# A change to a kernel

A Trainium2 kernel in raw Bass. Each change is traced through the code before it is run; then its result is given, and at the end why.

## The inputs

From the reference program:

~~~python
D_MODEL = 1024
BATCH = 1
SEQ = 256
DEPTH = 2
N_A = DEPTH // 2
N_B = DEPTH - N_A
N_DENSE = (DEPTH + 1) // 2
N_MOE = DEPTH // 2
GLA_HEADS = 4
GLA_DK = D_MODEL // 2 // GLA_HEADS
GLA_DV = D_MODEL // GLA_HEADS
GLA_QK = GLA_HEADS * GLA_DK
GLA_V = GLA_HEADS * GLA_DV
GLA_GATE_RANK = 16
GLA_GATE_NORM = 16.0
GLA_CHUNK = 64
GLA_IN = 2 * GLA_QK + GLA_V + GLA_GATE_RANK + GLA_V
SB_HEADS = 8
SB_HEAD_DIM = D_MODEL // SB_HEADS
SB_BLOCK = 128
FFN_DIM = 2816
N_EXPERTS = 8
TOP_K = 2
EXPERT_DIM = 3584
RMS_EPS = 1e-6
HEAD_DIM = 64
A_HEADS = 16
A_WIDTH = A_HEADS * HEAD_DIM
DILATED_PAIRS = ((128, 1), (512, 4), (2048, 16))
B_HEADS = D_MODEL // (2 * HEAD_DIM)
B_QK_WIDTH = 2 * B_HEADS * HEAD_DIM
B_V_DIM = 2 * HEAD_DIM
B_WIDTH = B_HEADS * B_V_DIM
IN_WIDTHS = (A_WIDTH, A_WIDTH, A_WIDTH, A_WIDTH,
             B_QK_WIDTH, B_QK_WIDTH, B_WIDTH, B_WIDTH,
             D_MODEL, D_MODEL)
IN_TOTAL = sum(IN_WIDTHS)
ROPE_THETA = 500000.0
ROPE_DIM = HEAD_DIM // 4
def setup_inputs(seed=0):
    out = dict(first_inputs(seed))
    for name, value in second_inputs(seed + 1).items():
        if name != "x":
            out[name + "_2"] = value
    return out
def setup_inputs(seed=0):
    import zlib
    import numpy as np
    out = dict(_drawn_inputs(seed))
    spreads = {}
    factors = {'norm_w_2': 3.996, 'lambda_k1_2': 3.127, 'subln_w_2': 8.0}
    for name, (base, spread) in spreads.items():
        noise = np.random.default_rng([zlib.crc32(name.encode()), seed]).standard_normal(out[name].shape)
        drawn = base * np.exp(spread * noise) if base else spread * noise
        out[name] = jnp.asarray(drawn.astype(out[name].dtype))
    for name, factor in factors.items():
        out[name] = (out[name] * factor).astype(out[name].dtype)
    return out
~~~

## The kernel

This version passes the check below. Parts that the changes do not touch are left out, as marked.

~~~python
import math
from contextlib import ExitStack, nullcontext
import concourse.bass as bass
from concourse import mybir
F32 = mybir.dt.float32
F32R = mybir.dt.float32r
I32 = mybir.dt.int32
ALU = mybir.AluOpType
ACT = mybir.ActivationFunctionType
AX = mybir.AxisListType.X
P = 128
D = 1024
S = 256
TT = S // P
KC = D // P
# ... lines 16 to 18 left out
GLA_QK, GLA_V = GLA_H * GLA_DK, GLA_H * GLA_DV
# ... lines 20 to 29 left out
A_H, A_HD = 16, 64
B_H, B_HD = 8, 64
NEG = -1e30
SLOT = 4 * 512
SPLIT = 3
LINE = 512
FIRST, SECOND = slice(0, SLOT // 2), slice(SLOT // 2, SLOT)
RING, RING_WIDE = 2, 4
MOE_RING = 7
G_ATTN0, G_FFN0, G_KV, G_ATTN1, G_FFN1, G_HY0, G_HY1 = (KC * i for i in range(7))
G_BGATE = 7 * KC
G_HEAD = G_BGATE + GLA_H
# ... lines 42 to 51 left out
def room(ctx, nc, name, shape, dt=F32):
# ... lines 53 to 59 left out
        self.sem = ctx.enter_context(nc.semaphore(name))
        self.base = 0
    def at(self, n):
        return self.base + n
    def close(self, n):
        self.base += n
class Sems:
    def __init__(self, K, names):
        self.of = {}
# ... lines 69 to 75 left out
    def at(self, name, n):
        return self.of[name].at(n)
    def close(self, **counts):
        for name, n in counts.items():
            self.of[name].close(n)
class Stream:
    def __init__(self, nc, ctx, prefix, high, low):
        self.nc, self.ctx, self.prefix, self.high, self.low = nc, ctx, prefix, high, low
        self.rounded = ctx.enter_context(nc.semaphore(prefix + "rounded"))
# ... lines 85 to 87 left out
        self.used = ctx.enter_context(nc.semaphore(prefix + "used"))
        self.landing = {}
        self.landed = {}
        self.last = {}
        self.tiles = []
        self.parts = {}
        self.issued = 0
        self.cursor = {"act": 0, "dve": 0}
        self.taken = 0
        self.slot = 0
        self.first_half = None
    def sem(self, slot):
        if slot not in self.landing:
            self.landing[slot] = self.ctx.enter_context(self.nc.semaphore(f"{self.prefix}landed_{slot}"))
            self.landed[slot] = 0
        return self.landing[slot]
# ... lines 104 to 108 left out
        parts = parts_of(memory)
        self.parts[n] = (parts, self.last[name] + 1 if name in self.last else 0)
        self.last[name] = n
# ... lines 112 to 117 left out
        (dst, src), = self.parts.pop(0)[0]
# ... lines 119 to 131 left out
    def round_tile(self, act, place, memory, landed, value, before, first_half=None):
# ... lines 133 to 159 left out
    def operand(self, place, cols):
        return self.high[:, place, cols], self.low[:, place, cols]
# ... lines 162 to 167 left out
def build(nc, I, out, stop=None, cap=CAP):
    with ExitStack() as ctx:
        K = Core()
        K.nc, K.I, K.ctx, K.cap = nc, I, ctx, cap
        K.block = ctx.enter_context(nc.Block())
        def sb(name, shape, dt=F32):
            return room(ctx, nc, name, shape, dt)
        K.h = sb("h", [P, TT, D])
        K.xT = (sb("xT_high", [P, KC, S], F32R), sb("xT_low", [P, KC, S], F32R))
        K.xn = sb("xn", [P, TT, D])
        K.ring = sb("ring", [P, RING, SLOT])
        high, low = sb("w_high", [P, SPLIT, SLOT], F32R), sb("w_low", [P, SPLIT, SLOT], F32R)
        K.consts = sb("consts_sb", [P, N_CONST])
        K.gains = sb("gains_sb", [P, N_GAINS])
        K.stat, K.sums, K.sums2 = sb("stat", [P, 4, TT]), sb("sums", [P, 2, TT]), sb("sums_again", [P, 2, TT])
        K.rstd, K.rstd1 = sb("rstd", [P, TT]), sb("rstd_first", [P, TT])
        K.bank = [ctx.enter_context(nc.psum_tensor(f"bank{i}", [P, 512], F32)) for i in range(8)]
        K.W = Stream(nc, ctx, "w_", high, low)
        K.s_x00, K.s_x01, K.s_half, K.s_x1, K.s_ident, K.s_consts, K.s_out = (ctx.enter_context(nc.semaphore(n)) for n in ("x_loaded_00", "x_loaded_01", "first_half_landed", "x_loaded_1", "ident_loaded", "consts_loaded", "out_stored"))
        K.mm, K.evac_act, K.evac_dve = (Sem(nc, ctx, n) for n in ("matmul", "evac_act", "evac_dve"))
        K.norm = {n: Sem(nc, ctx, n) for n in ("sumsq", "var", "std", "rstd", "xT_psum", "xT_high", "xT_low", "rowed", "sumsq2", "chain_norm", "std2",
                                               "h_scaled", "scaled_first", "scaled")}
        K.norm["chain"] = K.norm["chain_norm"]
        K.wr = tuple(sb("route_w_" + n, [P, KC, N_EXPERTS], F32R) for n in ("high", "low"))
        K.s_wr_high, K.s_wr_low = (ctx.enter_context(nc.semaphore("route_w_" + n)) for n in ("rounded", "rest"))
        K.gains_twice = sb("gains_twice", [P, KC])
        K.s_twice = ctx.enter_context(nc.semaphore("gains_twice"))
        K.w_router = sb("w_router", [P, KC, N_EXPERTS])
        K.s_router = ctx.enter_context(nc.semaphore("moe_router_loaded"))
        K.s_rows = ctx.enter_context(nc.semaphore("rows_loaded"))
        K.row_of_norm, K.row_last = sb("row_of_norm", [P, D]), sb("row_last", [P, D])
        K.lam_in = sb("lam_in", [P, 2, 4, B_HD])
        K.sems = {}
# ... lines 201 to 205 left out
        K.hy = K.sems
        K.const = lambda name: K.consts[:, C_AT[name][0]:C_AT[name][0] + C_AT[name][1]]
        K.ident = K.const("ident")
        K.slots = [(i, K.ring[:, i, :]) for i in range(RING)]
        before_hybrid = ctx.enter_context(ExitStack())
        wide = room(before_hybrid, nc, "ring_wide", [P, RING_WIDE - RING, SLOT], F32)
        K.slots_wide = K.slots + [(RING + i, wide[:, i, :]) for i in range(RING_WIDE - RING)]
        plan_weights(K)
        load_inputs(K)
        turn = gla(K, start_turn(K))
        with ExitStack() as shared:
# ... lines 217 to 219 left out
            turn = stick_breaking(K, turn)
        turn = moe(K, turn)
        before_hybrid.close()
        turn = hybrid(K, 0, turn)
# ... lines 224 to 228 left out
        def _(act):
            act.dma_start(K.ident, K.I["consts"][:, 0:P]).then_inc(K.s_ident, 16)
            act.dma_start(K.gains[:], K.I["gains"]).then_inc(K.s_ident, 16)
# ... lines 232 to 247 left out
def start_turn(K):
    turn = Turn(K, [(K.gains[:, G_ATTN0:G_ATTN0 + KC], K.xT)], ((4, 5), (6, 7)), lambda n, t: (K.s_x1 if n else (K.s_x00, K.s_x01)[t], 16))
    with nullcontext(K.block) as block:
        @block.tensor
        def _(pe):
            pe.wait_ge(K.s_ident, 32)
            turn.pe(pe, 0)
# ... lines 255 to 262 left out
        def _(dve):
            dve.wait_ge(K.s_ident, 32)
            K.nc.vector.tensor_tensor(K.gains_twice[:], K.gains[:, G_LAST:G_LAST + KC], K.gains[:, G_HY0:G_HY0 + KC], ALU.mult).then_inc(K.s_twice, 1)
            turn.dve(dve, 0)
            K.W.prepare(dve, "dve", 1)
    return turn
def store(K, out):
    with nullcontext(K.block) as block:
        @block.sync
        def _(sync):
            dst = out.rearrange("b (t p) d -> p (b t) d", p=P)
            for n, t in ((0, 0), (0, 1), (1, 0), (1, 1)):
                cols = slice(512 * n, 512 * (n + 1))
                sync.wait_ge(K.norm["scaled" if t else "scaled_first"].sem, n + 1)
                sync.dma_start(dst[:, t, cols], K.h[:, t, cols]).then_inc(K.s_out, 16)
            sync.wait_ge(K.s_out, 64)
def tile_parts(src):
    return lambda dst: [(dst, src)]
def plan_proj(K, name, n, slots, head=False, given=0):
    at = list(range(K.W.taken, K.W.taken + given))
    at += [K.W.plan(slots, tile_parts(K.I[name][2 * j + half])) for j, half in tile_order(n, head)[given:]]
    return at[::2]
def step_order(n):
    order = [("guA", 0), ("guB", 0)]
# ... lines 287 to 300 stand in the diff
def wait_projected_before(K, eng, beside):
    eng.wait_ge(K.evac_act.sem, beside.act_before)
    eng.wait_ge(K.evac_dve.sem, beside.dve_before)
class Turn:
    def __init__(self, K, targets, banks, ready):
        self.K, self.targets, self.banks, self.ready, self.nt = K, targets, banks, ready, len(targets)
        self.base = {}
        for name, n in (("sumsq", 4), ("var", 1), ("std", 1), ("rstd", 1), ("xT_psum", 4), ("xT_high", 4 * self.nt), ("xT_low", 4 * self.nt)):
            sem = K.norm[name]
            self.base[name] = sem.base
            sem.close(n)
    def wait(self, eng, name, n):
        eng.wait_ge(self.K.norm[name].sem, self.base[name] + n)
    def part(self, n, j, t):
        return 2 * self.nt * n + 2 * j + t + 1
    def operand(self, eng, n, t, j=0):
        self.wait(eng, "xT_low", self.part(n, j, t))
    def scaled(self, eng):
        self.wait(eng, "rstd", 1)
    def pe(self, pe, n):
        K = self.K
# ... lines 322 to 329 left out
    def act(self, act, n):
        K = self.K
        for j, (_, dst) in enumerate(self.targets):
            for t in range(TT):
# ... lines 334 to 337 left out
                for c in range(4):
                    last = K.nc.scalar.activation(self.piece(dst[0], n, t, c), K.bank[self.banks[n][t]][:, c * P:(c + 1) * P], ACT.Copy,
                                                  scale=self.gain(j, n, c))
                last.then_inc(K.norm["xT_high"].sem, 1)
    def dve(self, dve, n):
        K = self.K
        for j, (_, dst) in enumerate(self.targets):
# ... lines 345 to 351 left out
    def squares(self, act, n):
        K = self.K
# ... lines 354 to 357 left out
    def act_rest(self, act):
        self.root(act)
    def dve_rest(self, dve):
        self.inverse(dve)
    def late(self, dve):
        pass
    def total(self, dve):
        self.wait(dve, "sumsq", 4)
        self.K.nc.vector.scalar_tensor_tensor(out=self.K.stat[:, 0, :], in0=self.K.sums[:, 0, :], scalar=EPS * D, in1=self.K.sums[:, 1, :],
                                              op0=ALU.add, op1=ALU.add).then_inc(self.K.norm["var"].sem, 1)
# ... lines 368 to 372 left out
        self.K.nc.vector.reciprocal(self.K.rstd[:], self.K.stat[:, 1, :]).then_inc(self.K.norm["rstd"].sem, 1)
# ... lines 374 to 381 left out
        K = self.K
# ... lines 383 to 386 left out
    def total(self, dve):
        self.times_row(dve, 1, (0,))
        Turn.total(self, dve)
    def scale_first(self, act):
        K = self.K
# ... lines 392 to 396 left out
        K = self.K
        self.wait(dve, "rowed", 2)
        K.nc.vector.tensor_scalar(K.h[:, 1, 0:512], K.h[:, 1, 0:512], K.rstd[:, 1:2], None, ALU.mult).then_inc(K.norm["scaled"].sem, 1)
        K.nc.vector.scalar_tensor_tensor(out=K.h[:, 1, 512:D], in0=K.h[:, 1, 512:D], scalar=K.rstd[:, 1:2], in1=self.row[:, 512:D],
                                         op0=ALU.mult, op1=ALU.mult).then_inc(K.norm["scaled"].sem, 1)
# ... lines 402 to 410 left out
        K = self.K
# ... lines 412 to 417 left out
        K = self.K
# ... lines 419 to 423 left out
        K, n = self.K, 0
# ... lines 425 to 440 left out
        K = self.K
# ... lines 442 to 444 left out
        K.nc.vector.tensor_tensor(K.rstd[:], K.stat[:, 3, :], K.rstd1[:], ALU.mult).then_inc(K.norm["rstd"].sem, 1)
    def act_rest(self, act):
        self.root(act)
        self.squares_again(act, 0)
        self.squares_again(act, 1)
        self.root_again(act)
    def dve_rest(self, dve):
        self.times_row(dve, 0)
        self.times_row(dve, 1)
        self.inverse(dve)
        self.inverse_again(dve)
# ... lines 456 to 458 left out
        K = self.K
# ... lines 460 to 463 left out
def tile_order(n, head):
    first = [(0, 0), (1, 0), (0, 1), (1, 1)] if head else [(0, 0), (0, 1), (1, 0), (1, 1)]
    return first + [(j, half) for j in range(2, n) for half in range(2)]
def project(K, blocks, lhs, dst=None, head=None, tail=None, lhs_ready=(), target=lambda j: 0):
    nc, W = K.nc, K.W
    n, first = len(blocks), W.taken
    assert blocks[0] == first
    W.taken += 2 * n
    lhs = lhs if isinstance(lhs, list) else [lhs] * n
    add = dst is None
    if add:
        assert n == 2
        dst = lambda j, t: K.h[:, t, 512 * j:512 * (j + 1)]
    order = tile_order(n, head)
    with nullcontext(K.block) as block:
        @block.sync
        def _(sync):
            W.issue(sync)
# ... lines 482 to 548 left out
def added(K):
    base = (K.evac_act.base, K.evac_dve.base)
    return lambda n, t: ((K.evac_dve if t else K.evac_act).sem, base[t] + n + 1)
# ... lines 552 to 556 left out
        last = matmul3(nc, bank[:], tuple(x[:, kk, t * P:(t + 1) * P] for x in lhs), W.operand(place, slice(k * 512, (k + 1) * 512)),
                       start=(kk == 0), stop=(kk == KC - 1))
    return last
def transposes(nc, K, bank, srcs, width=P):
    for j, src in enumerate(srcs):
        last = nc.tensor.transpose(bank[:, j * width:(j + 1) * width], src, K.ident)
    return last
def gla(K, head):
    nc, W, B = K.nc, K.W, K.bank
    first, first_out = K.t_gla[0], K.t_gla_out[0]
    order = tile_order(6, True)
    assert first == W.taken == 0 and first_out == 12
    W.taken += 16
    with ExitStack() as ctx:
        def sb(name, shape):
            return room(ctx, nc, name, shape, F32)
        def sem(name):
            return K.ctx.enter_context(nc.semaphore(name))
        U = sb("gla_u", [P, TT, 2 * GLA_QK + 2 * GLA_V])
# ... lines 576 to 598 left out
        flat = lambda x: x[:].rearrange("p h s -> p (h s)")
# ... lines 600 to 603 left out
        ev = Sems(K, ("w_lr_high", "w_lr_low", "diag", "rows_psum", "rows", "lr", "lrT", "sigmoid", "z", "ln", "b", "exp", "end", "endexp", "qk_turned", "qd", "turned", "pT", "score", "masked", "values_out", "state", "silu",
                      "values", "squared", "head_var", "head_std", "yb", "ogT", "oT_high", "merged", "chain_b", "chain", "out"))
# ... lines 606 to 616 left out
        def projected(eng, j):
            eng.wait_ge(K.evac_act.sem, in_act + j + 1)
            eng.wait_ge(K.evac_dve.sem, in_dve + j + 1)
        with nullcontext(K.block) as block:
# ... lines 621 to 763 left out
            def _(act):
# ... lines 765 to 770 left out
                def tiles(upto):
                    W.prepare(act, "act", upto)
                def block_out(j):
                    act.wait_ge(K.mm.sem, K.mm.at(j + 1))
                    nc.scalar.activation(U[:, 0, 512 * j:512 * (j + 1)], B[(2 * j) % 4][:], ACT.Copy, scale=K.rstd[:, 0:1]).then_inc(K.evac_act.sem, 1)
# ... lines 776 to 778 left out
                def squares(g, t):
                    act.wait_ge(ev["values"], ev.at("values", out_index(g, t)))
                    for hd in heads(g):
                        nc.scalar.activation(K.xn[:, t, hd * GLA_DV:(hd + 1) * GLA_DV], pair(B[O_BANK[g, t]])[:, hd % 2, :], ACT.Square,
                                             accum_out=stat_at(0, g, t, hd % 2)).then_inc(ev["squared"], 1)
# ... lines 784 to 786 left out
                def silu(g):
# ... lines 788 to 790 left out
                def y_high(g, t):
                    act.wait_ge(ev["ogT"], ev.at("ogT", out_index(g, t)))
                    act.wait_ge(W.used, 11 + g)
                    for c in range(2):
                        ins = nc.scalar.activation(K.xT[0][:, 4 * g + c:4 * g + 4:2, t * P:(t + 1) * P], quad(B[YT_BANK[g, t]])[:, c:4:2, :], ACT.Copy,
                                                   scale=K.gains[:, G_HEAD + c:G_HEAD + c + 1])
# ... lines 797 to 810 left out
                nc.scalar.activation(rows[:], B[5][0:GLA_RANK, 0:S], ACT.Copy).then_inc(ev["rows"], 1)
# ... lines 812 to 814 left out
                then(nc.scalar.activation(flat(ab), flat(ab), ACT.Exp, scale=-1.0))
                nc.scalar.activation(flat(ab), flat(ab), ACT.Ln, bias=1.0).then_inc(ev["ln"], 1)
                tiles(8)
                block_out(2)
                tiles(9)
                act.wait_ge(ev["b"], ev.at("b", 1))
                nc.scalar.activation(flat(eb), flat(ab), ACT.Exp, scale=1.0 / GATE_NORM).then_inc(ev["exp"], 1)
# ... lines 822 to 830 stand in the diff
                squares(0, 0)
                block_out(4)
                squares(0, 1)
                tiles(13)
                root(0)
                silu(0)
                squares(1, 0)
# ... lines 838 to 851 left out
            def _(dve):
# ... lines 853 to 858 left out
                def tiles(upto):
                    W.prepare(dve, "dve", upto)
                def block_out(j):
                    dve.wait_ge(W.used, order.index((j, 1)) + 1)
                    nc.vector.tensor_scalar(U[:, 1, 512 * j:512 * (j + 1)], B[(2 * j + 1) % 4][:], K.rstd[:, 1:2], None, ALU.mult).then_inc(K.evac_dve.sem, 1)
# ... lines 864 to 934 left out
                nc.vector.tensor_tensor_scan(flat(ab), reset[:], flat(za), 0.0, ALU.mult, ALU.add).then_inc(ev["b"], 1)
                dve.wait_ge(ev["b"], ev.at("b", 1))
                ch = lambda x: flat(x).rearrange("p (n c) -> p n c", c=GLA_C)
                nc.vector.tensor_tensor(ch(za), ch(ab)[:, :, GLA_C - 1:GLA_C].broadcast_to([P, GLA_H * N_CHUNK, GLA_C]), ch(ab),
                                        ALU.subtract).then_inc(ev["end"], 1)
                block_out(2)
                tiles(9)
                for g in range(2):
                    dve.wait_ge(ev["qk_turned"], ev.at("qk_turned", 2 * g + 1))
                    dve.wait_ge(ev["exp"], ev.at("exp", 1))
                    nc.vector.scalar_tensor_tensor(out=two(qd, g), in0=B[4 + 2 * g][:], scalar=GLA_DK ** -0.5, in1=two(eb, g),
                                                   op0=ALU.mult, op1=ALU.mult).then_inc(ev["qd"], 1)
                for g in range(2):
                    dve.wait_ge(ev["qk_turned"], ev.at("qk_turned", 2 * g + 2))
                    dve.wait_ge(ev["exp"], ev.at("exp", 2))
                    nc.vector.tensor_tensor(two(ki, g), B[5 + 2 * g][:], two(enb, g), ALU.mult).then_inc(ev["qd"], 1)
# ... lines 951 to 959 stand in the diff
                tiles(11)
                next_state(1, 0)
                next_state(1, 1)
                next_state(0, 2)
                tiles(12)
                block_out(4)
# ... lines 966 to 980 left out
                add(0, 1)
                tail.dve(dve, 0)
                add(1, 0)
                add(1, 1)
# ... lines 985 to 991 stand in the diff
    nc, W, B = K.nc, K.W, K.bank
    N, first = FFN_STEPS, W.taken
    W.taken += 3 * N
    number = K.t_ffn
    with ExitStack() as ctx:
# ... lines 997 to 1001 left out
        tail = Turn(K, [(K.gains[:, G_KV:G_KV + KC], K.xT), (K.gains[:, G_ATTN1:G_ATTN1 + KC], K.xq)], ((4, 5), (6, 7)),
                    lambda n, t: (f["added"], first_added + 2 * n + t + 1))
        with nullcontext(K.block) as block:
            @block.sync
            def _(sync):
                W.issue(sync)
            @block.tensor
            def _(pe):
# ... lines 1010 to 1021 left out
                def turn(c):
                    pe.wait_ge(f["hid"], f.at("hid", 2 * c + 2))
                    if c >= 2:
                        pe.wait_ge(f["hT"], f.at("hT", c - 1))
                    transposes(nc, K, B[6 + c % 2], [hid[:, c % 2, t, part * P:(part + 1) * P] for part in range(2) for t in range(TT)]).then_inc(f["tp"], 1)
# ... lines 1027 to 1089 left out
            def _(dve):
                def low_turned(c):
                    dve.wait_ge(f["high"], f.at("high", c + 1))
                    flat = [x[:, c % 2, :, :].rearrange("p f s -> p (f s)") for x in hT]
# ... lines 1094 to 1104 left out
                for c in range(N):
# ... lines 1106 to 1111 left out
                    for t in range(TT):
                        dve.wait_ge(f["silu"], f.at("silu", 2 * c + t + 1))
# ... lines 1114 to 1118 left out
                    if 0 < c < N - 1:
                        W.prepare(dve, "dve", number["dn", c - 1] + 1 + SPLIT)
                low_turned(N - 1)
                add(0, 0)
                add(0, 1)
                W.prepare(dve, "dve", number["dn", N - 2] + 1 + SPLIT)
                add(1, 0)
                tail.dve(dve, 0)
# ... lines 1127 to 1182 stand in the diff
                        transposes(nc, K, B[b], [U[:, t, at + hd * P:at + (hd + 1) * P] for hd in (2 * i, 2 * i + 1) for t in range(TT)]).then_inc(e["turned"], 1)
# ... lines 1184 to 1293 stand in the diff
    return K.I["hy0_tiles"][2 * j + half]
def pair_tile(K, pair, u):
    return K.I["moe_tiles"][bass.ds(pair, 1), u].rearrange("e p n -> (e p) n")
class ExpertSems:
    def __init__(self, nc, ctx, prefix, stream, first, value, start):
        (self.sel, self.gath, self.xh, self.xg, self.silu, self.hid, self.tp, self.hh, self.hT, self.ya, self.yv, self.gps,
         self.gst, self.sc, self.add, self.half) = (
            ctx.enter_context(nc.semaphore(prefix + n)) for n in
# ... lines 1302 to 1307 left out
def moe(K, head):
    nc, W, B = K.nc, K.W, K.bank
    E, N, PAIRS = N_EXPERTS, MOE_STEPS, N_PAIRS
    STEPS = 2 * N
    order = step_order(STEPS)
# ... lines 1313 to 1315 left out
    with ExitStack() as ctx:
        def sb(name, shape, dt=F32):
            return room(ctx, nc, "moe_" + name, shape, dt)
# ... lines 1319 to 1322 left out
        for u in order:
            W.plan(slots, tile_parts(pair_tile(K, 0, number[u])))
        run0 = W.tiles[first:]
        per_slot = {}
        for kind, c in order:
            name = run0[number[kind, c]][1]
            per_slot[name] = per_slot.get(name, 0) + 16
# ... lines 1330 to 1336 stand in the diff
        table = sb("table", [1, E + 1], I32)
        sel = sb("sel", [P, TT, 2 * P], F32R)
        selT = sb("selT", [P, S], F32R)
        slot_gate = sb("slot_gate", [P, 1])
        rows = (sb("rows_high", [P, TT, D], F32R), sb("rows_low", [P, TT, D], F32R))
        xg = (sb("x_high", [P, KC, 2 * P], F32R), sb("x_low", [P, KC, 2 * P], F32R))
# ... lines 1343 to 1354 left out
        def gather(pe, G, n, turned):
            pe.wait_ge(G.sel, n + 1)
            pe.wait_ge(K.s_xn, TT)
            for g, b in enumerate(GATHERED):
                if g == 3 and turned is not None:
                    pe.wait_ge(G.hT, turned)
                for k in (2 * g, 2 * g + 1):
                    parts = [(i, t) for t in range(TT) for i in range(2)]
# ... lines 1363 to 1413 left out
            def turn(s):
                pe.wait_ge(G.hid, n * STEPS + s + 1)
                transposes(nc, K, turn_bank(s), [hid[:, s % 2, f * P:(f + 1) * P] for f in range(2)]).then_inc(G.tp, 1)
# ... lines 1417 to 1676 left out
        def sb(name, shape):
            return room(ctx, nc, "route_" + name, shape, F32)
# ... lines 1679 to 1691 left out
            def _(sync):
                K.W.issue(sync, K.W.cursor["dve"])
# ... lines 1694 to 1776 left out
BEFORE_A, BESIDE_A, BESIDE_B = (QA, KA, VA), (QB, KB, ZA, ZB, VB), (GA, GB)
# ... lines 1778 to 1818 left out
    def close(self):
        for sem in (self.K.mm, self.K.evac_act, self.K.evac_dve):
            sem.close(self.n)
# ... lines 1822 to 1843 left out
            def _(sync):
                W.issue(sync, W.cursor["dve"])
            @block.tensor
            def _(pe):
                head.pe(pe, 0)
            @block.scalar
            def _(act):
                act.wait_ge(K.s_twice, 1)
                head.act(act, 0)
                head.squares(act, 0)
            @block.vector
            def _(dve):
                dve.wait_ge(K.s_rows, 176)
                dve.wait_ge(K.s_twice, 1)
                head.dve(dve, 0)
    with ExitStack() as ctx:
        attention = ctx.enter_context(ExitStack())
        def sb(name, shape, dt=F32, ctx=attention):
            return room(ctx, nc, f"hy{layer}_{name}", shape, dt)
# ... lines 1863 to 1886 left out
        def close(**counts):
            for name, n in counts.items():
                E[name].close(n)
# ... lines 1890 to 1892 left out
        def take_q(act, dst, g, n, bank):
            wait(act, "qk_turned", 2 * n + 1)
            nc.scalar.activation(dst(2, 2 * g), B[bank][:], ACT.Copy).then_inc(E["q_out"].sem, 1)
        def take_k(dve, dst, g, n, bank):
            wait(dve, "qk_turned", 2 * n + 2)
            nc.vector.tensor_copy(dst(2, 2 * g), B[bank][:]).then_inc(E["k_out"].sem, 1)
# ... lines 1899 to 1913 left out
            def _(sync):
                W.issue(sync)
# ... lines 1916 to 1924 left out
                def turn(h):
                    wait(pe, "weights", h + 1)
                    if h:
                        wait(pe, "pT", h)
                    transposes(nc, K, B[1], [pc[:, h % 2, i * P:(i + 1) * P] for i in range(3)]).then_inc(E["turned"].sem, 1)
# ... lines 1930 to 2107 left out
            def _(sync):
                W.issue(sync)
            @block.tensor
            def _(pe):
                def score(h):
                    for m in range(2):
                        if h:
                            wait(pe, "masked", 4 * (h - 1) + 2 * m + 2)
                        scores(B[m], b_q, b_k, h, 64 * m).then_inc(E["score"].sem, 1)
                def turn(h):
                    wait(pe, "weights", h + 1)
                    if h:
                        wait(pe, "pT", h)
                    transposes(nc, K, B[2], [pc[:, h % 2, i * P:(i + 1) * P] for i in range(3)]).then_inc(E["turned"].sem, 1)
# ... lines 2122 to 2256 left out
            def _(sync):
                W.issue(sync)
            @block.tensor
            def _(pe):
                def turn(src, j, bank):
                    t, hf = j // 2, j % 2
                    transposes(nc, K, B[bank], [src[:, t, (4 * hf + c) * P:(4 * hf + c + 1) * P] for c in range(4)]).then_inc(E["turned"].sem, 1)
# ... lines 2264 to 2491 left out
~~~

## The check

Each version is built for the chip and then run in the instruction-level simulator with its race detector on. The run must end, and the outputs must be finite and agree with the reference within bounds. A version can fail by a data race, a semaphore race, a deadlock, NaN or inf, wrong values, a read of memory that it has not written, or a refusal by the build. The simulator fills memory that was never written with NaN and refuses most reads of bytes that still belong to an earlier tile.

## Change 1, to the kernel above

~~~diff
--- before.py
+++ after.py
@@ -287,14 +287,14 @@
     for c in range(1, n):
         order += [("guA", c), ("guB", c), ("dn", c - 1)]
     return order + [("dn", n - 1)]
+SB_BLOCKS = ((0, 0), (1, D), (3, 512), (4, D + 512), (2, 2 * D), (5, 2 * D + 512))
 def plan_weights(K):
     I, wide = K.I, K.slots_wide
     K.t_gla = plan_proj(K, "gla_in_tiles", 6, wide, True)
     K.t_gla_out = plan_proj(K, "gla_out_tiles", 2, wide, True)
     K.t_ffn = {u: K.W.plan(wide, tile_parts(I["ffn_tiles"][i])) for i, u in enumerate(step_order(FFN_STEPS))}
-    sb_in = plan_proj(K, "sb_in_tiles", 6, wide, True)
-    K.t_sb = [sb_in[:3], sb_in[3:]]
-    K.t_sb_out = plan_proj(K, "sb_out_tiles", 2, wide)
+    K.t_sb = [K.W.plan(wide, tile_parts(I["sb_in_tiles"][2 * SB_BLOCKS[j][0] + half])) for j, half in tile_order(6, True)]
+    K.t_sb_out = plan_proj(K, "sb_out_tiles", 2, wide, True)
 def wait_all(eng, waits):
     for sem, n in waits:
         eng.wait_ge(sem, n)
@@ -822,9 +822,9 @@
                 nc.scalar.activation(flat(enb), flat(ab), ACT.Exp, scale=-1.0 / GATE_NORM).then_inc(ev["exp"], 1)
                 act.wait_ge(ev["end"], ev.at("end", 1))
                 nc.scalar.activation(flat(za), flat(za), ACT.Exp, scale=1.0 / GATE_NORM).then_inc(ev["endexp"], 1)
-                tiles(10)
                 block_out(3)
                 ke_out(0)
+                tiles(10)
                 tiles(11)
                 ke_out(1)
                 tiles(12)
@@ -951,9 +951,9 @@
                 dve.wait_ge(ev["endexp"], ev.at("endexp", 1))
                 for g in range(2):
                     nc.vector.tensor_tensor(two(ke, g), B[5 + 2 * g][:], two(za, g), ALU.mult).then_inc(ev["qd"], 1)
-                tiles(10)
                 masked(0)
                 block_out(3)
+                tiles(10)
                 masked(1)
                 next_state(0, 0)
                 next_state(0, 1)
@@ -985,7 +985,7 @@
         K.mm.close(6)
         K.evac_act.close(8)
         K.evac_dve.close(8)
-        ev.close(exp=2, z=1, ln=1, silu=2, values=4, oT_high=4, head_var=2, head_std=2, squared=8, score=2, qk_turned=4, yb=8,
+        ev.close(exp=2, z=1, ln=1, silu=2, values=4, oT_high=4, head_var=2, head_std=2, squared=8, score=2, qk_turned=4, yb=8, out=3,
                  chain=4, chain_b=2, turned=2, pT=2, masked=2, values_out=6, sigmoid=1, merged=4)
     return tail
 def ffn(K, head):
@@ -1127,56 +1127,65 @@
                 add(1, 1)
     f.close(gu=N, silu=2 * N, hid=2 * N, tp=N, high=N, hT=N, down=3, added=4)
     return tail
-def staged(n, stages):
-    for i in range(n + max(lag for lag, _ in stages)):
-        for lag, f in stages:
-            if 0 <= i - lag < n:
-                f(i - lag)
 def stick_breaking(K, head):
     nc, B, W = K.nc, K.bank, K.W
     W3 = 3 * P
+    first, first_out = K.t_sb[0], K.t_sb_out[0]
+    order, out_order = tile_order(6, True), tile_order(2, True)
+    assert first == W.taken and first_out == first + 12
+    W.taken += 16
     with ExitStack() as ctx:
         def sb(name, shape):
             return room(ctx, nc, name, shape, F32)
-        def sem(name):
-            return K.ctx.enter_context(nc.semaphore("sb_" + name))
         U, xq = K.sb_u, K.xq
-        lhs = [K.xT, xq, K.xT]
-        project(K, K.t_sb[0], lhs, lambda j, t: U[:, t, D * j:D * j + 512], head=head, target=lambda j: j % 2)
+        oT = xq
+        lhs = [K.xT, xq, K.xT, xq, K.xT, K.xT]
+        dst = lambda j, t: U[:, t, SB_BLOCKS[j][1]:SB_BLOCKS[j][1] + 512]
         kT, qT = sb("sb_kT", [P, SB_H, S]), sb("sb_qT", [P, SB_H, S])
         la = sb("sb_la", [P, 2, 2, W3])
-        keep = sb("sb_keep", [P, 2, 2, W3])
+        drop = sb("sb_drop", [P, 2, 2, W3])
         mw = sb("sb_mw", [P, 2, 2, W3])
         beta = sb("sb_beta", [P, 2, 2, W3])
         e = Sems(K, ("turned", "q_out", "k_out", "score", "abs", "expn", "ln", "zp", "keep", "mkeep", "beta", "stay", "logw", "exp", "weights", "values",
-                     "oT_high", "oT"))
+                     "oT_high", "oT", "out"))
         SC = SB_HD ** -0.5
-        beside = Beside(K, K.t_sb[1], lambda j, t: U[:, t, D * j + 512:D * (j + 1)], (B[6], B[7]), lhs)
-        order = [("turn", 0), ("score", 0), ("tile", 0), ("turn", 1), ("tile", 1), ("score", 1), ("stay", 0), ("tile", 2), ("stay", 1),
-                 ("tile", 3), ("values", 0), ("turn", 2), ("score", 2), ("tile", 4), ("values", 1), ("turn", 3), ("score", 3),
-                 ("tile", 5), ("stay", 2), ("stay", 3), ("values", 2), ("values", 3)]
-        oT = xq
-        assert order.index(("values", 0)) > order.index(("tile", 3))
+        in_act, in_dve = K.evac_act.base, K.evac_dve.base
+        tail = Turn(K, [(K.gains[:, G_FFN1:G_FFN1 + KC], K.xT)], ((4, 5), (6, 7)),
+                    lambda n, t: ((K.evac_dve.sem, in_dve + 6 + n + 1) if t else (K.evac_act.sem, in_act + 6 + n + 1)))
+        VALUES_BANK = (4, 5, 6, 7)
+        STAY_BANK = (4, 6, 6, 4)
         flat = lambda x, i: x[:, i % 2, :, :].rearrange("p h w -> p (h w)")
         mask2 = K.const("sbmask").unsqueeze(1).broadcast_to([P, 2, W3])
-        def walk(**parts):
-            for what, i in order:
-                parts[what](i)
+        def projected(eng, j):
+            eng.wait_ge(K.evac_act.sem, in_act + j + 1)
+            eng.wait_ge(K.evac_dve.sem, in_dve + j + 1)
         with nullcontext(K.block) as block:
             @block.sync
             def _(sync):
                 W.issue(sync)
             @block.tensor
             def _(pe):
+                def tile_in(v, t):
+                    j, half = order[v]
+                    if j >= 2 and half == 0:
+                        evac, base = ((K.evac_act, in_act), (K.evac_dve, in_dve))[t]
+                        pe.wait_ge(evac.sem, base + j - 1)
+                    if j < 2:
+                        if half == 0 and (j, t) != (0, 0):
+                            pe.wait_ge(*head.ready(1, j))
+                        head.operand(pe, half, t, j)
+                    last = block_half(nc, B[(2 * j + t) % 4], lhs[j], W, (first + v) % SPLIT, t, half, pe, first + v + 1)
+                    if t == 1:
+                        last.then_inc(W.used, 1)
+                    elif half == 1:
+                        last.then_inc(K.mm.sem, 1)
                 def turn(i):
-                    if i == 0:
-                        wait_projected_before(K, pe, beside)
+                    if i % 2 == 0:
+                        projected(pe, i)
+                        projected(pe, i + 1)
                     if i == 2:
-                        pe.wait_ge(K.evac_act.sem, K.evac_act.at(2))
-                        pe.wait_ge(K.evac_dve.sem, K.evac_dve.at(2))
-                    if i >= 2:
-                        pe.wait_ge(e["oT"], e.at("oT", i - 1))
-                    if i:
+                        pe.wait_ge(e["logw"], e.at("logw", 2))
+                    if i % 2:
                         pe.wait_ge(e["q_out"], e.at("q_out", i))
                         pe.wait_ge(e["k_out"], e.at("k_out", i))
                     for b, at in ((5, D), (4, 0)):
@@ -1184,110 +1193,274 @@
                 def score(i):
                     pe.wait_ge(e["q_out"], e.at("q_out", i + 1))
                     pe.wait_ge(e["k_out"], e.at("k_out", i + 1))
-                    if i:
-                        pe.wait_ge(e["beta"], e.at("beta", 2 * i))
+                    if i == 2:
+                        pe.wait_ge(e["logw"], e.at("logw", 4))
+                    if i % 2:
+                        pe.wait_ge(e["zp"], e.at("zp", 2 * i))
                     for g in range(2):
-                        z, h = B[g], 2 * i + g
+                        z, h = B[6 + g], 2 * i + g
                         nc.tensor.matmul(z[:, 0:S], kT[:, h, 0:P], qT[:, h, :], start=True, stop=True)
                         nc.tensor.matmul(z[:, S:W3], kT[:, h, P:S], qT[:, h, P:S], start=True, stop=True).then_inc(e["score"], 1)
                 def stay(i):
                     pe.wait_ge(e["mkeep"], e.at("mkeep", i + 1))
-                    if i:
-                        pe.wait_ge(e["logw"], e.at("logw", 2 * i))
+                    if i == 0:
+                        pe.wait_ge(e["k_out"], e.at("k_out", 2))
+                        pe.wait_ge(e["q_out"], e.at("q_out", 2))
+                    if i == 1 or i == 2:
+                        pe.wait_ge(e["zp"], e.at("zp", 4 * i))
+                    if i == 3:
+                        pe.wait_ge(e["oT"], e.at("oT", 2))
                     for g in range(2):
-                        b, m = B[2 + g], mw[:, i % 2, g, :]
+                        b, m = B[STAY_BANK[i] + g], mw[:, i % 2, g, :]
                         nc.tensor.matmul(b[:, 0:S], K.const("later"), m[:, 0:S], start=True, stop=True, skip_group_check=True)
                         nc.tensor.matmul(b[:, P:S], K.const("ones"), m[:, S:W3], start=False, stop=True, skip_group_check=True)
                         nc.tensor.matmul(b[:, S:W3], K.const("later"), m[:, S:W3], start=True, stop=True, skip_group_check=True).then_inc(e["stay"], 1)
                 def values(i):
                     pe.wait_ge(e["weights"], e.at("weights", i + 1))
-                    pe.wait_ge(e["k_out"], e.at("k_out", min(i + 2, 4)))
-                    if i:
-                        pe.wait_ge(e["oT"], e.at("oT", i))
-                    if i == 2:
-                        pe.wait_ge(K.evac_act.sem, K.evac_act.at(3))
-                        pe.wait_ge(K.evac_dve.sem, K.evac_dve.at(3))
+                    projected(pe, 4 + i // 2)
+                    if i < 2:
+                        pe.wait_ge(e["k_out"], e.at("k_out", 4))
+                        pe.wait_ge(e["q_out"], e.at("q_out", 4))
                     for g in range(2):
-                        h, b, x = 2 * i + g, B[4][:, g * S:(g + 1) * S], mw[:, i % 2, g, :]
+                        h, b, x = 2 * i + g, B[VALUES_BANK[i]][:, g * S:(g + 1) * S], mw[:, i % 2, g, :]
                         v = U[:, :, 2 * D + h * P:2 * D + (h + 1) * P]
                         nc.tensor.matmul(b, v[:, 0, :], x[:, 0:S], start=True, stop=True, skip_group_check=True)
                         last = nc.tensor.matmul(b[:, P:S], v[:, 1, :], x[:, S:W3], start=False, stop=True, skip_group_check=True)
                     last.then_inc(e["values"], 1)
-                walk(turn=turn, score=score, stay=stay, values=values, tile=lambda v: beside.pe(pe, v))
+                def tile_out(j, half, t):
+                    tile = first_out + out_order.index((j, half))
+                    pe.wait_ge(e["oT"], e.at("oT", 2 * half + 2))
+                    if half == 0:
+                        projected(pe, 4 + j)
+                    return block_half(nc, B[2 * j + t], oT, W, tile % SPLIT, t, half, pe, tile + 1)
+                for v in range(4):
+                    tile_in(v, 0)
+                    tile_in(v, 1)
+                    if v == 0:
+                        head.pe(pe, 1)
+                tile_in(4, 0)
+                turn(0)
+                tile_in(4, 1)
+                score(0)
+                tile_in(5, 0)
+                turn(1)
+                tile_in(5, 1)
+                score(1)
+                tile_in(6, 0)
+                tile_in(6, 1)
+                tile_in(7, 0)
+                stay(0)
+                tile_in(7, 1)
+                stay(1)
+                tile_in(8, 0)
+                turn(2)
+                tile_in(8, 1)
+                score(2)
+                tile_in(9, 0)
+                turn(3)
+                tile_in(9, 1)
+                score(3)
+                tile_in(10, 0)
+                values(0)
+                values(1)
+                tile_in(10, 1)
+                tile_in(11, 0)
+                stay(2)
+                tile_in(11, 1)
+                stay(3)
+                tile_out(0, 0, 0)
+                tile_out(0, 0, 1).then_inc(W.used, 1)
+                tile_out(1, 0, 0)
+                values(2)
+                values(3)
+                tile_out(0, 1, 0).then_inc(e["out"], 1)
+                tile_out(0, 1, 1).then_inc(e["out"], 1)
+                tile_out(1, 0, 1).then_inc(W.used, 2)
+                tail.pe(pe, 0)
+                tile_out(1, 1, 0).then_inc(e["out"], 1)
+                tile_out(1, 1, 1).then_inc(W.used, 1)
             @block.scalar
             def _(act):
-                def turn(i):
+                def tiles(upto):
+                    W.prepare(act, "act", first + upto)
+                def block_out(j):
+                    act.wait_ge(K.mm.sem, K.mm.at(j + 1))
+                    nc.scalar.activation(dst(j, 0), B[(2 * j) % 4][:], ACT.Copy, scale=K.rstd[:, 0:1]).then_inc(K.evac_act.sem, 1)
+                def take_q(i):
                     act.wait_ge(e["turned"], e.at("turned", 2 * i + 1))
                     nc.scalar.activation(qT[:, 2 * i:2 * i + 2, :].rearrange("p h s -> p (h s)"), B[5][:], ACT.Copy).then_inc(e["q_out"], 1)
-                def score(i):
-                    for g in range(2):
-                        act.wait_ge(e["score"], e.at("score", 2 * i + g + 1))
-                        if i >= 2:
-                            act.wait_ge(e["keep"], e.at("keep", i - 1))
-                        nc.scalar.activation(la[:, i % 2, g, :], B[g][:, 0:W3], ACT.Abs, scale=SC).then_inc(e["abs"], 1)
-                    act.wait_ge(e["abs"], e.at("abs", 2 * i + 2))
+                def size(i):
+                    act.wait_ge(e["zp"], e.at("zp", 2 * i + 2))
+                    if i >= 2:
+                        act.wait_ge(e["keep"], e.at("keep", i - 1))
+                    nc.scalar.activation(flat(la, i), flat(beta, i), ACT.Abs).then_inc(e["abs"], 1)
+                def exp_of_size(i):
+                    act.wait_ge(e["abs"], e.at("abs", i + 1))
                     nc.scalar.activation(flat(la, i), flat(la, i), ACT.Exp, scale=-1.0).then_inc(e["expn"], 1)
+                def log(i):
                     act.wait_ge(e["expn"], e.at("expn", i + 1))
                     nc.scalar.activation(flat(la, i), flat(la, i), ACT.Ln, bias=1.0).then_inc(e["ln"], 1)
-                def stay(i):
+                def weight(i):
                     act.wait_ge(e["logw"], e.at("logw", 2 * i + 2))
                     nc.scalar.activation(flat(beta, i), flat(beta, i), ACT.Exp).then_inc(e["exp"], 1)
-                def values(i):
+                def o_high(i):
                     act.wait_ge(e["values"], e.at("values", i + 1))
-                    nc.scalar.activation(oT[0][:, 2 * i:2 * i + 2, :].rearrange("p h s -> p (h s)"), B[4][:], ACT.Copy).then_inc(e["oT_high"], 1)
-                W.prepare(act, "act", beside.first + SPLIT)
-                walk(turn=turn, score=score, stay=stay, values=values, tile=lambda v: beside.act(act, v))
+                    nc.scalar.activation(oT[0][:, 2 * i:2 * i + 2, :].rearrange("p h s -> p (h s)"), B[VALUES_BANK[i]][:], ACT.Copy).then_inc(e["oT_high"], 1)
+                tiles(3)
+                head.squares(act, 1)
+                head.act(act, 1)
+                tiles(4)
+                head.act_rest(act)
+                head.scaled(act)
+                tiles(5)
+                block_out(0)
+                tiles(6)
+                block_out(1)
+                tiles(7)
+                take_q(0)
+                tiles(8)
+                size(0)
+                take_q(1)
+                block_out(2)
+                size(1)
+                exp_of_size(0)
+                exp_of_size(1)
+                log(0)
+                log(1)
+                tiles(9)
+                tiles(10)
+                block_out(3)
+                weight(0)
+                weight(1)
+                tiles(11)
+                take_q(2)
+                tiles(12)
+                size(2)
+                take_q(3)
+                block_out(4)
+                size(3)
+                exp_of_size(2)
+                exp_of_size(3)
+                log(2)
+                log(3)
+                tiles(13)
+                o_high(0)
+                o_high(1)
+                tiles(14)
+                block_out(5)
+                weight(2)
+                weight(3)
+                tiles(15)
+                tiles(16)
+                o_high(2)
+                o_high(3)
+                act.wait_ge(K.s_router, 16)
+                nc.scalar.activation(K.wr[0][:], K.w_router[:], ACT.Copy).then_inc(K.s_wr_high, 1)
+                tail.act(act, 0)
+                tail.squares(act, 0)
             @block.vector
             def _(dve):
-                def turn(i):
+                def tiles(upto):
+                    W.prepare(dve, "dve", first + upto)
+                def block_out(j):
+                    dve.wait_ge(W.used, first + order.index((j, 1)) + 1)
+                    nc.vector.tensor_scalar(dst(j, 1), B[(2 * j + 1) % 4][:], K.rstd[:, 1:2], None, ALU.mult).then_inc(K.evac_dve.sem, 1)
+                def take_k(i):
                     dve.wait_ge(e["turned"], e.at("turned", 2 * i + 2))
                     nc.vector.tensor_copy(kT[:, 2 * i:2 * i + 2, :].rearrange("p h s -> p (h s)"), B[4][:]).then_inc(e["k_out"], 1)
-                def score(i):
-                    dve.wait_ge(e["abs"], e.at("abs", 2 * i + 2))
+                def scaled(i):
                     if i >= 2:
-                        dve.wait_ge(e["beta"], e.at("beta", 2 * i - 2))
+                        dve.wait_ge(e["weights"], e.at("weights", i - 1))
                     for g in range(2):
-                        ins = nc.vector.tensor_scalar(keep[:, i % 2, g, :], B[g][:, 0:W3], SC, 0.0, ALU.mult, ALU.max)
-                    ins.then_inc(e["zp"], 1)
-                    dve.wait_ge(e["zp"], e.at("zp", i + 1))
+                        dve.wait_ge(e["score"], e.at("score", 2 * i + g + 1))
+                        nc.vector.tensor_scalar(beta[:, i % 2, g, :], B[6 + g][:, 0:W3], SC, None, ALU.mult).then_inc(e["zp"], 1)
+                def dropped(i):
                     dve.wait_ge(e["ln"], e.at("ln", i + 1))
-                    nc.vector.scalar_tensor_tensor(out=flat(keep, i), in0=flat(keep, i), scalar=-1.0, in1=flat(la, i),
-                                                   op0=ALU.mult, op1=ALU.subtract).then_inc(e["keep"], 1)
+                    nc.vector.scalar_tensor_tensor(out=flat(drop, i), in0=flat(beta, i), scalar=0.0, in1=flat(la, i),
+                                                   op0=ALU.max, op1=ALU.add).then_inc(e["keep"], 1)
                     dve.wait_ge(e["keep"], e.at("keep", i + 1))
                     if i >= 2:
                         dve.wait_ge(e["values"], e.at("values", i - 1))
-                    nc.vector.tensor_tensor(mw[:, i % 2, :, :], keep[:, i % 2, :, :], mask2, ALU.mult).then_inc(e["mkeep"], 1)
-                    if i >= 2:
-                        dve.wait_ge(e["weights"], e.at("weights", i - 1))
-                    for g in range(2):
-                        nc.vector.scalar_tensor_tensor(out=beta[:, i % 2, g, :], in0=B[g][:, 0:W3], scalar=SC, in1=keep[:, i % 2, g, :],
-                                                       op0=ALU.mult, op1=ALU.add).then_inc(e["beta"], 1)
-                def stay(i):
-                    dve.wait_ge(e["beta"], e.at("beta", 2 * i + 2))
+                    nc.vector.tensor_tensor(mw[:, i % 2, :, :], drop[:, i % 2, :, :], mask2, ALU.mult).then_inc(e["mkeep"], 1)
+                    nc.vector.tensor_tensor(flat(beta, i), flat(beta, i), flat(drop, i), ALU.subtract).then_inc(e["beta"], 1)
+                def stayed(i):
+                    dve.wait_ge(e["beta"], e.at("beta", i + 1))
                     for g in range(2):
                         dve.wait_ge(e["stay"], e.at("stay", 2 * i + g + 1))
-                        nc.vector.tensor_tensor(beta[:, i % 2, g, :], beta[:, i % 2, g, :], B[2 + g][:, 0:W3], ALU.add).then_inc(e["logw"], 1)
+                        nc.vector.tensor_tensor(beta[:, i % 2, g, :], beta[:, i % 2, g, :], B[STAY_BANK[i] + g][:, 0:W3], ALU.subtract).then_inc(e["logw"], 1)
+                def weighed(i):
                     dve.wait_ge(e["exp"], e.at("exp", i + 1))
                     nc.vector.tensor_tensor(mw[:, i % 2, :, :], beta[:, i % 2, :, :], mask2, ALU.mult).then_inc(e["weights"], 1)
-                def values(i):
+                def o_low(i):
                     dve.wait_ge(e["oT_high"], e.at("oT_high", i + 1))
                     high, low = (x[:, 2 * i:2 * i + 2, :].rearrange("p h s -> p (h s)") for x in oT)
-                    nc.vector.tensor_tensor(low, B[4][:], high.bitcast(F32), ALU.subtract).then_inc(e["oT"], 1)
-                W.prepare(dve, "dve", beside.first + SPLIT)
-                walk(turn=turn, score=score, stay=stay, values=values, tile=lambda v: beside.dve(dve, v))
-        beside.close()
-        e.close(turned=8, q_out=4, k_out=4, score=8, ln=4, exp=4, values=4, weights=4, oT_high=4)
-        tail = Turn(K, [(K.gains[:, G_FFN1:G_FFN1 + KC], K.xT)], ((4, 5), (6, 7)), added(K))
-        with nullcontext(K.block) as block:
-            @block.scalar
-            def _(act):
-                act.wait_ge(K.s_router, 16)
-                nc.scalar.activation(K.wr[0][:], K.w_router[:], ACT.Copy).then_inc(K.s_wr_high, 1)
-            @block.vector
-            def _(dve):
+                    nc.vector.tensor_tensor(low, B[VALUES_BANK[i]][:], high.bitcast(F32), ALU.subtract).then_inc(e["oT"], 1)
+                def add(j, t):
+                    if j and t:
+                        dve.wait_ge(W.used, first_out + 4)
+                    else:
+                        dve.wait_ge(e["out"], e.at("out", 2 * j + t + 1))
+                    x = K.h[:, t, 512 * j:512 * (j + 1)]
+                    nc.vector.tensor_tensor(x, B[2 * j + t][:], x, ALU.add).then_inc((K.evac_dve if t else K.evac_act).sem, 1)
+                tiles(3)
+                head.total(dve)
+                head.dve(dve, 1)
+                tiles(4)
+                head.dve_rest(dve)
+                head.scaled(dve)
+                tiles(5)
+                block_out(0)
+                tiles(6)
+                block_out(1)
+                tiles(7)
+                take_k(0)
+                scaled(0)
+                tiles(8)
+                take_k(1)
+                scaled(1)
+                block_out(2)
+                dropped(0)
+                dropped(1)
+                tiles(9)
+                stayed(0)
+                tiles(10)
+                stayed(1)
+                block_out(3)
+                weighed(0)
+                weighed(1)
+                tiles(11)
+                take_k(2)
+                scaled(2)
+                tiles(12)
+                take_k(3)
+                scaled(3)
+                block_out(4)
+                dropped(2)
+                dropped(3)
+                tiles(13)
+                o_low(0)
+                o_low(1)
+                tiles(14)
+                stayed(2)
+                stayed(3)
+                block_out(5)
+                weighed(2)
+                weighed(3)
+                tiles(15)
+                tiles(16)
+                o_low(2)
+                o_low(3)
                 dve.wait_ge(K.s_wr_high, 1)
                 nc.vector.tensor_tensor(K.wr[1][:], K.w_router[:], K.wr[0][:].bitcast(F32), ALU.subtract).then_inc(K.s_wr_low, 1)
-        project(K, K.t_sb_out, oT, tail=tail, lhs_ready=[(e["oT"], e.at("oT", 4))])
+                add(0, 0)
+                add(0, 1)
+                tail.dve(dve, 0)
+                add(1, 0)
+                add(1, 1)
+        K.mm.close(6)
+        K.evac_act.close(8)
+        K.evac_dve.close(8)
+        e.close(turned=8, q_out=4, k_out=4, score=8, ln=4, exp=4, values=4, weights=4, oT_high=4, out=3)
     return tail
 def next_tile(K, u):
     j, half = tile_order(20, True)[u]
@@ -1330,7 +1503,7 @@
         with nullcontext(K.block) as block:
             @block.sync
             def _(sync):
-                sync.wait_ge(W.used, K.t_sb_out[0] + 1)
+                sync.wait_ge(W.used, K.t_sb_out[0] + 3)
                 W.issue(sync, W.cursor["dve"])
         posm = sb("slot_of", [P, TT, E + 2])
         gate = sb("gate", [P, TT, E + 2])
~~~

### Trace

1. Hunks in order.
 - `plan_weights`: `t_sb` becomes 12 head-ordered tiles through `SB_BLOCKS`; `t_sb_out` becomes head-ordered.
 - gla ACT and DVE: `tiles(10)` moves below `block_out(3)`.
 - gla close: gains `out=3`.
 - `staged` is dropped.
 - `stick_breaking`: one hand-interleaved block. Banks 0-3 take projections and output, 4-7 turns, scores, stay and values. `drop` replaces `keep`; `oT = xq`.
 - moe sync: waits for `used` +3 instead of +1.

2. Do columns and operands match the old layout? Before, blocks 0,1,2 went to `D*j` and 3,4,5 to `D*j+512`, with xT,xq,xT each time. `SB_BLOCKS` gives (0,0),(1,D),(3,512),(4,D+512),(2,2D),(5,2D+512), with lhs xT,xq,xT,xq,xT,xT. The pairing is unchanged.

3. Banks 0-3 on input. Block j uses `(2*j+t)%4`. For j=2, half 0, PE waits `base + 1`, which is block 0's evacuation; j=5 waits base+4, block 3's. For j<2, bank 1 waits `head.ready(1, 0)` and banks 2,3 wait `ready(1, 1)`, so all four of ffn's `add`s have been issued or finished as each bank needs. Bank 0 waits for `head.operand`, which follows add(0,0). If ffn's adds read banks `2n+t` (their lines are left out), these waits cover them.

4. Banks 4-7. turn(0) writes 5 and 4, which head's n=0 turn used; `operand` for j=0 and j=1 has covered those reads. turn(1) waits q_out/k_out 1. stay(0), banks 4,5, waits k_out 2 and q_out 2. turn(2) waits logw 2. turn(3) waits q_out/k_out 3. values(0), values(1) wait 4 of each. stay(3), banks 4,5, waits oT 2, both values read. `tail.pe(pe, 0)` follows values(3), whose weights 4 implies logw 8. Banks 6,7: score(0) follows v=3, whose operand waits cover the head's n=1 turn; score(1) waits zp 2; stay(1) zp 4; score(2) logw 4; score(3) zp 6; stay(2) zp 8; values(2) waits weights 3, hence logw 6. Every reuse has a wait.

5. SBUF reuse. `size(2)` overwrites la parity 0 after keep 1. `scaled(2)` overwrites beta after weights 1. `dropped(2)` overwrites mw after values 1; stay(0)'s read precedes via logw 2. `weighed(0)` overwrites mw after exp 1, hence logw 2, hence stay 2. DVE rereads beta in `dropped` after ln, which follows ACT's zp wait; it rereads drop after the `keep` wait. The in-place Exp waits abs and Ln waits expn. The Trainium skill says a same-engine read after write on VectorE needs a wait; these have one.

6. oT over xq: xq is last read by v=7 (block 3). `o_high(0)` waits values 1, which PE issues after v=10's first part; the skill's TensorE page says matmuls complete in program order. Closed.

7. Arithmetic. drop = max(z,0)+ln(1+exp(-|z|)), the negative of the old keep. beta = z-drop, then minus the sum from `later`/`ones`. Same as z+keep plus the summed keep. Signs agree. Each DVE operation has at most one PSUM tensor.

8. Deadlock walk, tiles relative to first. tiles(3) precedes everything. tiles(4) needs tile 0 used; PE finishes v=0, then `head.pe(pe, 1)`, which `head.act`/`head.dve` need. tiles(5) needs v=1. v=4 waits block_out(0), which follows tiles(5) and needs v=2. tiles(7) needs v=3, before take_q(0)/take_k(0); turn(0) sits after tile_in(4,0). tiles(8) needs tile 4, done before score(0) but for ACT/DVE takes already issued. size(0) needs zp 2; scaled(0) precedes DVE's tiles(8). block_out(2) needs v=5, after turn(1). tiles(9), tiles(10) need tiles 5 and 6; DVE's stayed(0) precedes tiles(10), and stay(0) sits inside v=7, which needs only tiles(8). Middle is clear.

9. Late part. values(0) needs block_out(4), which both engines issue before dropped(2) and `exp_of_size(2)`. tiles(13) needs tile 9; tiles(14) tile 10, after o_high(1)/o_low(1), whose values precede tile_in(10,1). stay(3) needs oT 2, already issued on DVE. tiles(15) needs tile 11, before stay(3). tiles(16) needs used 13, from tile_out(0,0,1), which needs tile 12, oT 2 and block_out(4). values(2) needs weights 3, issued before tiles(15). tile_out(1,1) needs tile 15, prepared before the adds; tail.pe needs add(0,1), after out 2. No cycle.

10. Does `then_inc(W.used, 2)` mislead a waiter? Used goes first_out+1, +3 (tiles 13 and 14 both finished), +4. No wait is satisfied early. `out` rises three times, and add(1,1) waits first_out+4. Fine.

11. Two engines increment evac_act: ACT six times, then DVE's add(0,0). add follows out 1, after `projected(pe, 5)` in values(2), so ACT's six are ordered first. tail's `ready` uses in_act+6+n+1; totals are 8, matching the close.

12. Shared names: gla must close `out` because `e` now bases on it. The adds of gla lie in left-out lines; block code of the same form increments it three times. The other open names (abs, zp, beta among them) were left open before too.

13. gla move: tiles(10) prepares tile 9, (4,1). Would PE need tile 9 before score(0), on which `masked(0)` waits? PE's lines are left out, so nothing printed shows a cycle; block_out(3) itself needs only tile 7.

14. moe's early DMA may reuse stick-breaking memory. At +1, values(2) and values(3) would still read U and mw; +3 comes from tile_out(1,0,1), after both. tile_out(1,1) still reads xq afterwards. The old +1 also left output tiles reading xq, so the same placement question existed with more reads outstanding; the ring's allocation lines are left out.

15. Weighing: banks, SBUF reuse, counts and queue order all close on quoted waits. The riskiest access is the moe weight landing over stick-breaking buffers, closed for U and mw by `K.t_sb_out[0] + 3`. What remains is unseen lines in gla and moe. The forecast is a pass.

Verdict before the run: it passes the check (chance of passing: 77 in 100).

### Result

The version passed the check. It also gave the right result on a Trainium2 chip.

## Why change 1 passed

A near version failed with a data race:

~~~text
RaceCondition: Single-core race (core 0)
WRITE(moe_ring) without proper synchronization with prior op READ(sb_u) which is PE instruction #1783, but this WRITE is only synchronized with PE instructions through #1770. The current op is SDMA packets on HWDGE queue of SP (qSPDynamicHW) engines 0,1,2,3,4,5,6,7,8,9,10,11,12,13,14,15 (#89 on engine 0).
Prior Instruction I-3276 :  PE Matmult wait:S[evac_dve]>=14 out=[dt.float32@bank6_set:[[512, 128], [1, 256]]] in=[dt.float32@sb_mw_set:[[1536, 128], [1, 256]], dt.float32@sb_u_set+2560:[[6144, 128], [1, 128]]] start_tensor_calc=True stop_tensor_calc=True tile_size=(128, 128) tile_position=(0, 0) 
[cut]
~~~

From that version to this one:

~~~diff
--- before.py
+++ after.py
@@ -1504,5 +1504,5 @@
             @block.sync
             def _(sync):
-                sync.wait_ge(W.used, K.t_sb_out[0] + 1)
+                sync.wait_ge(W.used, K.t_sb_out[0] + 3)
                 W.issue(sync, W.cursor["dve"])
         posm = sb("slot_of", [P, TT, E + 2])
~~~

The easiest place to break was the early load of the MoE weights. While the stick-breaking block still runs, the sync queue issues DMAs into `moe_ring`, and the message shows that this buffer shares memory with `sb_u`.

The new PE order puts `values(2)` and `values(3)` after `tile_out(0, 0, 1).then_inc(W.used, 1)`. The count `K.t_sb_out[0] + 1` is therefore reached while both have yet to read `U`. The near version waited for that count. Its message names a PE matmul writing bank6 and reading `sb_u_set+2560`. That is `values(2)`: `VALUES_BANK[2]` is 6, and `2 * D + h * P` is 2048 + 4*128 = 2560. Its wait of 14 on evac_dve fits `projected(pe, 5)`.

This version waits `K.t_sb_out[0] + 3`. Only `tile_out(1, 0, 1).then_inc(W.used, 2)` brings the count there, and PE issues it after `values(3)`. The rule comes from a skill page: matmuls start and complete in program order, so that increment covers every read of `U`. The message supplies the overlap of the two buffers, and that a DMA write must be synchronized with the PE reads of the memory it overwrites.

The PSUM bank reuses within the stick-breaking block close on printed waits, such as `e.at("logw", 4)` before `score(2)` and `e.at("oT", 2)` before `stay(3)`. The simulator and the chip run each passed separately.

The trace in hindsight. Step 14 decided it: it saw that at +1 `values(2)` and `values(3)` would still read `U`, and that +3 comes from `tile_out(1, 0, 1)`, after both. Step 10 correctly counted the increment of 2 as two finished tiles. The near version's message confirms the `sb_u` half; for `mw` no run names an overlap.

Steps 3, 12, 13 and 14 rested partly on left-out lines: ffn's adds, gla's three `out` increments ("block code of the same form" was a guess), gla's PE order, and where the ring lies. The simulator pass settles these for the checker, including that the last reads of xq by `tile_out(1, 1, ...)` raise no race. The chip run shows a right result there.

To carry over. When a rewrite reorders PE work around a counter that also releases an early DMA into shared memory, find which matmul now brings the counter to the awaited value and check that every PE reader of the overlaid buffer is issued before it.
